# A change to a kernel

A Trainium2 kernel in Tile for eight cores. Each change is traced through the code before it is run; then its result is given, and at the end why.

## The inputs

From the reference program:

~~~python
D_MODEL = 1024
BATCH = 1
SEQ = 512
DEPTH = 1
D_MIX = D_MODEL
CONV_CH = D_MIX // 2
CONV_GROUPS = 8
CONV_K = 3
ATT_HEADS = 8
ATT_W = D_MIX - CONV_CH
HEAD_DIM = ATT_W // ATT_HEADS
Q_BLOCK = 128
PROJ_COLS = 3 * CONV_CH + 3 * ATT_W + ATT_HEADS
PEER_HEADS = 8
N_KEYS = 128
N_EXPERTS = N_KEYS * N_KEYS
PEER_TOPK = 16
D_KEY = 256
TOKEN_CHUNK = 128
EPS = 1e-6
kernel_name = "hymba_conv_fox_peer_adaln_block"
_drawn_inputs = setup_float32
def setup_float32(seed: int = 0) -> dict:
    key = jax.random.key(0)
    ks = jax.random.split(key, 17)
    nrm = jax.random.normal
    f32 = jnp.float32
    return {
        "x": nrm(ks[0], (BATCH, SEQ, D_MODEL), f32),
        "c": nrm(ks[1], (BATCH, D_MODEL), f32),
        "w_ada": nrm(ks[2], (DEPTH, D_MODEL, 6 * D_MODEL), f32) * (0.5 * D_MODEL ** -0.5),
        "b_ada": 0.01 * nrm(ks[3], (DEPTH, 6 * D_MODEL), f32),
        "norm1_g": 1.0 + 0.02 * nrm(ks[4], (DEPTH, D_MODEL), f32),
        "w_in": nrm(ks[5], (DEPTH, D_MODEL, PROJ_COLS), f32) * D_MODEL ** -0.5,
        "b_fgate": jax.random.uniform(ks[6], (DEPTH, ATT_HEADS), f32, 1.0, 4.0),
        "conv_w": nrm(ks[7], (DEPTH, CONV_K, CONV_CH), f32) * CONV_K ** -0.5,
        "q_norm_g": 1.0 + 0.02 * nrm(ks[8], (DEPTH, HEAD_DIM), f32),
        "k_norm_g": 1.0 + 0.02 * nrm(ks[9], (DEPTH, HEAD_DIM), f32),
        "w_out": nrm(ks[10], (DEPTH, D_MIX, D_MODEL), f32) * D_MIX ** -0.5,
        "norm2_g": 1.0 + 0.02 * nrm(ks[11], (DEPTH, D_MODEL), f32),
        "w_peer_q": nrm(ks[12], (DEPTH, D_MODEL, PEER_HEADS * D_KEY), f32) * D_MODEL ** -0.5,
        "sub_keys_1": nrm(ks[13], (DEPTH, N_KEYS, D_KEY // 2), f32) * (D_KEY // 2) ** -0.5,
        "sub_keys_2": nrm(ks[14], (DEPTH, N_KEYS, D_KEY // 2), f32) * (D_KEY // 2) ** -0.5,
        "expert_u": nrm(ks[15], (DEPTH, N_EXPERTS, D_MODEL), f32) * D_MODEL ** -0.5,
        "expert_v": nrm(ks[16], (DEPTH, N_EXPERTS, D_MODEL), f32) * 0.5,
    }
def setup_float32(seed=0):
    import zlib
    import numpy as np
    out = dict(_drawn_inputs(seed))
    spreads = {}
    factors = {'b_ada': 3.659,
     'norm1_g': 4.715,
     'q_norm_g': 64.0,
     'k_norm_g': 64.0,
     'norm2_g': 39.632,
     'b_fgate': 16.799}
    for name, (base, spread) in spreads.items():
        noise = np.random.default_rng([zlib.crc32(name.encode()), seed]).standard_normal(out[name].shape)
        drawn = base * np.exp(spread * noise) if base else spread * noise
        out[name] = __import__('jax').numpy.asarray(drawn.astype(out[name].dtype))
    for name, factor in factors.items():
        out[name] = (out[name] * factor).astype(out[name].dtype)
    return out
def setup_inputs():
    return {k: jnp.asarray(v).astype(jnp.bfloat16) for k, v in setup_float32(0).items()}
~~~

## The kernel

This version passes the check below. Parts that the changes do not touch are left out, as marked.

~~~python
from concourse import mybir
import concourse.bass as bass
F = mybir.dt.float32
B = mybir.dt.bfloat16
U = mybir.dt.uint16
A = mybir.AluOpType
ACT = mybir.ActivationFunctionType
AX = mybir.AxisListType
NS = mybir.DependencyClass.NoSync
SH = ("core_a", "core_b", "hbm")
NEG = -3.0e38
EPS = 1e-6
def input_shard_spec():
    return {
        "w_ada": (None, None, SH),
        "b_ada": (None, SH),
        "b_fgate": (None, SH),
        "conv_w": (None, None, SH),
        "expert_u": (None, SH, None),
        "expert_v": (None, SH, None),
    }
def kernel(tc, ins, outs):
    nc = tc.nc
    V, S, P, T, D = nc.vector, nc.scalar, nc.gpsimd, nc.tensor, nc.sync
# ... lines 25 to 27 left out
    with tc.sbuf_pool(name="sb", bufs=1) as sb:
# ... lines 29 to 33 left out
        def st(shape, dt, name, tag=None, bufs=None, pool=None):
            kw = {}
            if bufs:
                kw["bufs"] = bufs
            return (pool or cur[0]).tile(shape, dt, name=name, tag=tag or name, **kw)
        def pt(shape, dt, name, tag, bufs):
            return cps_[0].tile(shape, dt, name=name, tag=tag, bufs=bufs)
        def gate(dma, mm, cls=mybir.DependencyClass.Sync):
            tc.add_manual_dep(dma.ins, mm.ins.name,
                              mybir.DependencyInfo(cls, mybir.DependencyReason.DATA),
                              reason="issue order")
# ... lines 45 to 48 left out
        PARTS = [(0, 0, 16), (1, 0, 16), (2, 0, 16), (3, 0, 8), (3, 8, 8)]
# ... lines 50 to 56 left out
        P.affine_select(out=identf[:], in_=onesf[:], compare_op=A.is_equal, fill=0.0, base=0,
                        pattern=[[-1, 128]], channel_multiplier=1)
# ... lines 59 to 70 left out
        xn = [xbig[:, 2048 * i : 2048 * i + 2048].rearrange("p (a d) -> p a d", a=2) for i in range(2)]
        xT = xbig[:, 4096:8192].rearrange("p (k t) -> p k t", t=512)
        vec = st([32, 128], B, "vec")
        n2v = st([8, 128], B, "n2v")
        S.dma_start(out=vec[0:8, :], in_=ins["c"][0, :].rearrange("(k p) -> k p", p=128))
# ... lines 76 to 78 left out
        P.dma_start(out=vec[16:22, :], in_=ins["b_ada"][0, :].rearrange("(k p) -> k p", p=128))
        P.dma_start(out=vec[8:16, :], in_=ins["norm1_g"][0, :].rearrange("(k p) -> k p", p=128))
# ... lines 81 to 86 left out
        for w in range(2):
            win_t = win[w][:, :, 0:192].rearrange("p k (j c) -> p k j c", c=64)
            js = slice(3 - 3 * w, 6 - 3 * w)
            if w == 0:
                D.dma_start(out=wfg[:], in_=ins["w_in"][0, :, bass.ds(pid + 3072, 1)].rearrange("(k p) c -> p (k c)", p=128))
            if w == 0:
                for k in range(8):
                    D.dma_start(out=win_t[:, k, :, :], in_=win_v[:, k, js, bass.ds(pid * 64, 64)])
            else:
                for j in range(3):
                    D.dma_start(out=win_t[:, :, j, :], in_=win_v[:, :, j, bass.ds(pid * 64, 64)])
        gq = st([64, 1], B, "gq")
        gk = st([64, 1], B, "gk")
# ... lines 100 to 102 left out
        P.dma_start(out=gq[:], in_=ins["q_norm_g"][0, :].rearrange("(p o) -> p o", o=1))
        P.dma_start(out=gk[:], in_=ins["k_norm_g"][0, :].rearrange("(p o) -> p o", o=1))
        P.dma_start(out=bfg[:], in_=ins["b_fgate"][:, :].to_broadcast([128, 1]))
        cmask = st([128, 128], B, "cmask")
        P.memset(cmask[:], 0.0)
        P.affine_select(out=cmask[:], in_=cmask[:], compare_op=A.is_ge, fill=-1.0e30, base=0,
                        pattern=[[-1, 128]], channel_multiplier=1)
        Ut = st([128, 128], F, "Ut")
        P.affine_select(out=Ut[:], in_=onesf[:], compare_op=A.is_ge, fill=0.0, base=0,
                        pattern=[[1, 128]], channel_multiplier=-1)
        iotaI = st([128, 128, 16], B, "iotaI")
        P.iota(iotaI[:], pattern=[[1, 128], [0, 16]], base=0, channel_multiplier=0,
               allow_small_or_imprecise_dtypes=True)
        bmask = st([128, 8, 16], B, "bmask")
        P.memset(bmask[:], 1.0)
        P.affine_select(out=bmask[:], in_=bmask[:], compare_op=A.is_ge, fill=0.0, base=0,
                        pattern=[[-16, 8], [0, 16]], channel_multiplier=1)
        P.affine_select(out=bmask[:], in_=bmask[:], compare_op=A.is_ge, fill=0.0, base=15,
                        pattern=[[16, 8], [0, 16]], channel_multiplier=-1)
        self_ = st([128, 16], F, "self_")
        selb = st([128, 16], B, "selb")
        cur[0] = early_pool
        qT = st([128, 512], F, "qT")
        kT = st([128, 512], F, "kT")
        V.memset(qT[64:68, :], 1.0)
        blk = st([128, 128], B, "blk")
        P.memset(blk[:], 0.0)
# ... lines 130 to 133 left out
        P.affine_select(out=nsel[:], in_=nsel[:], compare_op=A.is_equal, fill=0.0, base=-64,
                        pattern=[[-1, 4]], channel_multiplier=1)
        rsel = st([8, 2, 128], B, "rsel")
        P.memset(rsel[:], 1.0)
        P.affine_select(out=rsel[:], in_=rsel[:], compare_op=A.is_ge, fill=0.0, base=-4,
                        pattern=[[-2, 2], [0, 128]], channel_multiplier=1)
        P.affine_select(out=rsel[:], in_=rsel[:], compare_op=A.is_ge, fill=0.0, base=5,
                        pattern=[[2, 2], [0, 128]], channel_multiplier=-1)
# ... lines 142 to 148 left out
        isc = S.activation(sce[:], sce[:], ACT.Exp, scale=-1.0)
        V.tensor_scalar(sce[:], sce[:], 1.0, None, A.add)
        V.reciprocal(sce[:], sce[:])
        V.tensor_tensor(sc32[:], sce[:], vf[:, 0:8], A.mult)
# ... lines 153 to 158 left out
                imp = T.matmul(mps[:, i, :], lhsT=wada[:, kt, 128 * i : 128 * i + 128], rhs=sc2[:, kt, :],
                         start=(kt == 0), stop=(kt == 7))
        vps2 = pt([128, 32], B, "vps2", "b", 1)
        T.transpose(vps2[:, 0:22], vec[0:22, :], identb[0:22, 0:22])
        V.tensor_copy(vf[:, 8:22], vps2[:, 8:22])
        mod0 = st([128, 6], F, "mod0")
        mods = st([128, 6], F, "mods")
        V.tensor_tensor(mod0[:], mps[:, :, 0], vf[:, 16:22], A.add)
        imods = V.tensor_tensor(mods[:], mod0[:], mps[:, :, 1], A.add)
        coll = tc.collective(
            replica_groups=G8,
            shared_outs=[modall[:], yrecv[:], h2all[:]] + [t[:] for t in Gr + yr + finr],
            sems=17,
        )
        with coll as cc:
            cc.remote_dma_broadcast_einops(modall[:], mods[:], remote_sem=cc.sems[0], repeat="R p f -> S p R f")
            cc.wait_inc(cc.sems[0], 16, acquire=[modall[:]])
            mv = modall[:].rearrange("p r i -> p (r i)")
            sh1, sc1, g1 = mv[:, 0:8], mv[:, 8:16], mv[:, 16:24]
            sh2, scl2, g2 = mv[:, 24:32], mv[:, 32:40], mv[:, 40:48]
            ssx = st([128, 4], F, "ssx")
            xsq = st([128, 2, 1024], B, "xsq")
            for i in range(4):
                x_i = xn[i // 2][:, i % 2, :]
                gate(S.activation(xsq[:, i % 2, :], x_i, ACT.Square, accum_out=ssx[:, i : i + 1]), isc, NS)
            for i in range(4):
                tp = pt([128, 8, 128], B, "xtp", "eu"[i % 2], 1)
                for kt in range(8):
                    xt = T.transpose(tp[:, kt, :], xn[i // 2][:, i % 2, kt * 128 : kt * 128 + 128], identb[:])
                    gate(xt, imp, NS)
                gate(V.tensor_copy(xT[:, :, i * 128 : i * 128 + 128], tp[:]), imods, NS)
            warm = pt([128, 512], F, "warm", "b", 1)
            for i in range(14):
                gate(T.matmul(warm[:, 0:128], lhsT=identb[:], rhs=onesb[:], start=True, stop=True), xt, NS)
            def rsqrt_small(dst, src, mean, nm, newton, after=None):
                a = st(list(src.shape), F, nm + "a")
                r0 = st(list(src.shape), F, nm + "r")
                t0 = st(list(src.shape), F, nm + "t")
                first = V.tensor_scalar(a[:], src, mean, EPS, A.mult, A.add)
                if after is not None:
                    gate(first, after, NS)
                S.activation(r0[:], a[:], ACT.Ln)
                if not newton:
                    return S.activation(dst, r0[:], ACT.Exp, scale=-0.5)
                S.activation(r0[:], r0[:], ACT.Exp, scale=-0.5)
                V.tensor_tensor(t0[:], r0[:], r0[:], A.mult)
                V.tensor_tensor(t0[:], t0[:], a[:], A.mult)
                V.tensor_scalar(t0[:], t0[:], -0.5, 1.5, A.mult, A.add)
                V.tensor_tensor(dst, t0[:], r0[:], A.mult)
                return a
            A1 = st([128, 8], F, "A1")
            A2 = st([128, 8], F, "A2", pool=sb)
            ia1 = V.scalar_tensor_tensor(A1[:], sc1, 1.0, vf[:, 8:16], A.add, A.mult)
            eun = st([128, 16, 1024], B, "eun", tag="big1", pool=sb)
            eu_v = ins["expert_u"][0, :, :].rearrange("(k p) d -> p k d", p=128)
            for q in range(8):
                gate(D.dma_start(out=eun[:, 2 * q : 2 * q + 2, :], in_=eu_v[:, 2 * q : 2 * q + 2, :]), ia1)
            wout = st([128, 8, 1024], B, "wout", tag="wout", pool=sb)
            D.dma_start(out=wout[0:64, :, :], in_=ins["w_out"][0, 0:512, :].rearrange("(s p) d -> p s d", p=64))
            D.dma_start(out=wout[64:128, :, :], in_=ins["w_out"][0, 512:1024, :].rearrange("(s p) d -> p s d", p=64))
            gate(P.dma_start(out=cw[:], in_=ins["conv_w"][0, :, :].rearrange("k p -> p k")), ia1)
            gate(P.dma_start(out=n2v[:], in_=ins["norm2_g"][0, :].rearrange("(k p) -> k p", p=128)), ia1)
            gate(P.dma_start(out=skn[:, 0, :], in_=ins["sub_keys_1"][0, :, :]), ia1)
            gate(P.dma_start(out=skn[:, 1, :], in_=ins["sub_keys_2"][0, :, :]), ia1)
            sh1b = st([128, 8, 8], B, "sh1b")
            P.memset(sh1b[:], 0.0)
            sh1w = sh1b[:, :, 0:4].rearrange("p k (a b) -> p k a b", b=2)
            sh1c = sh1.unsqueeze(2).to_broadcast([128, 8, 2])
            V.tensor_copy(sh1w[:, :, :, 0], sh1c)
            ilo = V.tensor_tensor(sh1w[:, :, :, 1], sh1c, sh1w[:, :, :, 0], A.subtract)
            rinv = st([128, 4], F, "rinv")
            va = rsqrt_small(rinv[:], ssx[:], 1.0 / 1024, "rx", True)
            rowc = st([128, 4, 4], F, "rowc")
            rowb = st([128, 4, 8], B, "rowb")
            V.tensor_tensor(rowc[:, :, 0], va[:], rinv[:], A.mult)
            V.tensor_copy(rowc[:, :, 1], rowc[:, :, 0])
            V.tensor_scalar(rowc[:, :, 2], va[:], 64.0 * EPS, None, A.mult)
            V.tensor_copy(rowc[:, :, 3], rinv[:])
            V.tensor_copy(rowb[:, :, 0:2], rowc[:, :, 0:2])
            V.tensor_tensor(rowb[:, :, 2:4], rowc[:, :, 0:2], rowb[:, :, 0:2], A.subtract)
            rb2 = rowb[:, :, 4:8].rearrange("p i (a b) -> p i a b", b=2)
            V.tensor_copy(rb2[:, :, :, 0], rowc[:, :, 2:4])
            V.tensor_tensor(rb2[:, :, :, 1], rowc[:, :, 2:4], rb2[:, :, :, 0], A.subtract)
            NC = (193, 192)
            def fold(w):
                for kt in range(8):
                    hi = w0s[:, 0, kt, :] if w == 0 else w1s[:, kt, 64:256]
                    S.activation(hi, win[w][:, kt, :], ACT.Copy, scale=A1[:, kt : kt + 1])
                    if w == 0:
                        los = [(w0s[:, 1, kt, :], hi, win[0][:, kt, :])]
                    else:
                        los = [(w1s[:, kt, 0:64], w1s[:, kt, 64:128], win[1][:, kt, 0:64]),
                               (w1s[:, kt, 256:384], w1s[:, kt, 128:256], win[1][:, kt, 64:192])]
                    for lo, h, src in los:
                        V.scalar_tensor_tensor(lo, src, A1[:, kt : kt + 1], h, A.mult, A.subtract)
            def proj_qk(kts):
                for kt in kts:
                    for h in range(2):
                        T.matmul(psQK[:], lhsT=w0s[:, h, kt, 0:128], rhs=xT[:, kt, :],
                                 start=(kt == 0 and h == 0), stop=False, skip_group_check=True)
                        for i in range(4):
                            T.matmul(psVF[:, i, :], lhsT=xT[:, kt, i * 128 : i * 128 + 128],
                                     rhs=w0s[:, h, kt, 128:193],
                                     start=(kt == 0 and h == 0 and i == 0), stop=False, skip_group_check=True)
            def proj_conv(kts):
                for kt in kts:
                    for h in range(2):
                        T.matmul(psZ[:], lhsT=w1s[:, kt, 128 * h + 128 : 128 * h + 256], rhs=xT[:, kt, :],
                                 start=(kt == 0 and h == 0), stop=False)
                    T.matmul(psC[:], lhsT=w1s[:, kt, 0:128], rhs=xT[:, kt, :], start=(kt == 0), stop=(kt == 7), skip_group_check=True)
            def shift(w, tag):
                a = pt([128, 193], F, "shps", tag, 1)
                for kt in range(8):
                    T.matmul(a[0:8, 0 : NC[w]], lhsT=sh1b[:, kt, :], rhs=win[w][:, kt, :], start=(kt == 0), stop=(kt == 7))
                n = NC[w]
                b = st([8, 2, 193], B, f"shw{w}")
                S.activation(b[:, 0, 0:n], a[0:8, 0:n], ACT.Copy)
                V.tensor_tensor(b[:, 1, 0:n], a[0:8, 0:n], b[:, 0, 0:n], A.subtract)
                return b
            def eu_transpose(et, tag, nb, dve, after=None):
                tpe = pt([128, 8, 128], B, "tpe", tag, nb)
                for kt in range(8):
                    T.transpose(tpe[:, kt, :], eun[:, et, kt * 128 : kt * 128 + 128], identb[:])
                dst = euT[et // 8][:, et % 8, :, :]
                ie = V.tensor_copy(dst, tpe[:]) if dve else S.activation(dst, tpe[:], ACT.Copy)
                if after is not None:
                    gate(ie, after, NS)
            euT = [None, st([128, 8, 8, 128], B, "euT1", pool=sb, tag="eut1")]
            P.tensor_copy(win[0][:, :, 192], wfg[:])
            psQK = pt([128, 512], F, "psQK", "a", 2)
            psVF = pt([128, 4, 65], F, "psVF", "a", 2)
            psZ = pt([128, 512], F, "psZ", "d", 2)
            psC = pt([128, 512], F, "psC", "d", 2)
            fold(0)
            fold(1)
            spm_cm.__exit__(None, None, None)
            order = tc.manual_schedule(engines={mybir.EngineType.SP, mybir.EngineType.PE})
            order.__enter__()
            proj_qk(range(3))
            rps = pt([8, 512], F, "rps", "b", 1)
            for i in range(4):
                T.matmul(rps[:, 128 * i : 128 * i + 128], lhsT=rowb[:, i, :], rhs=identb[:], start=True, stop=True)
            rowv = st([8, 512], B, "rowv")
            S.activation(rowv[:], rps[:], ACT.Copy)
            proj_qk(range(3, 5))
            shw0 = shift(0, "c")
            proj_qk(range(5, 7))
            proj_qk(range(7, 8))
            for h in range(2):
                T.matmul(psQK[:], lhsT=shw0[:, h, 0:128], rhs=rowv[:], start=False, stop=(h == 1), skip_group_check=True)
            for h in range(2):
                for i in range(4):
                    T.matmul(psVF[:, i, :], lhsT=rowv[:, 128 * i : 128 * i + 128], rhs=shw0[:, h, 128:193],
                             start=False, stop=(h == 1), skip_group_check=True)
            hp = tc.high_priority(offset=260)
            hp.__enter__()
            psN = pt([128, 512], F, "psN", "u", 1)
            qsq = st([128, 512], B, "qsq")
            rq = st([128, 512], F, "rq")
            gkf = st([64, 1], F, "gkf")
            gqk = st([64, 1], F, "gqk")
            P.tensor_scalar(gkf[:], gk[:], 0.125, None, A.mult)
            P.tensor_tensor(gqk[:], gq[:], gkf[:], A.mult)
            T.matmul(psN[:], lhsT=rsel[:, 0, :], rhs=rowv[:], start=True, stop=False, skip_group_check=True)
            HV = [slice(0, 256), slice(256, 512)]
            for hv in HV:
                S.activation(qsq[:, hv], psQK[:, hv], ACT.Square)
            zf = st([128, 4], F, "zf")
            lf = st([128, 2, 4], F, "lf")
            l0 = lf[:, 0, :]
            V.tensor_tensor(zf[:], psVF[:, :, 64], rinv[:], A.mult)
            V.tensor_tensor(zf[:], zf[:], bfg[:].to_broadcast([128, 4]), A.add)
            V.scalar_tensor_tensor(l0, zf[:], -1.0, zf[:], A.mult, A.min)
            vb = st([128, 4, 64], B, "vb")
            V.tensor_tensor(vb[:], psVF[:, :, 0:64], rinv[:].unsqueeze(2).to_broadcast([128, 4, 64]), A.mult)
            proj_conv(range(1))
            for hv in HV:
                T.matmul(psN[:, hv], lhsT=blk[:], rhs=qsq[:, hv], start=False, stop=True, skip_group_check=True)
            shw1 = shift(1, "e")
            for q, hv in enumerate(HV):
                S.activation(rq[:, hv], psN[:, hv], ACT.Ln, scale=1.0 / 64)
                S.activation(rq[:, hv], rq[:, hv], ACT.Exp, scale=-0.5)
                if q == 0:
                    S.activation(l0, l0, ACT.Exp)
                    S.activation(l0, l0, ACT.Ln, bias=1.0)
                    V.scalar_tensor_tensor(l0, zf[:], 0.0, l0, A.min, A.subtract)
                    V.memset(lf[:, 1, 0:1], 0.0)
                    for b in range(3):
                        V.tensor_tensor(lf[:, 1, b + 1 : b + 2], lf[:, 1, b : b + 1], lf[:, 0, b : b + 1], A.add)
                V.tensor_tensor(kT[0:64, hv], psQK[64:128, hv], rq[64:128, hv], A.mult)
                V.scalar_tensor_tensor(qT[0:64, hv], psQK[0:64, hv], gqk[:, 0:1], rq[0:64, hv], A.mult, A.mult)
            psW = pt([128, 128], F, "psW", "c", 1)
            T.matmul(psW[64:68, :], lhsT=lf[:, 0, :], rhs=Ut[:], start=True, stop=False)
            T.matmul(psW[64:68, :], lhsT=lf[:, 1, :], rhs=onesf[:], start=False, stop=True)
            for b in range(4):
                S.activation(kT[64:68, 128 * b : 128 * b + 128], psW[64:68, :], ACT.Copy, scale=nsel[64:68, b : b + 1])
            n2p = pt([128, 8], B, "n2p", "b", 1)
            T.transpose(n2p[:], n2v[:], identb[0:8, 0:8])
            V.tensor_copy(vf[:, 22:30], n2p[:])
            proj_conv(range(1, 4))
            rT = pt([128, 512], F, "rT", "b", 1)
            T.matmul(rT[:], lhsT=rsel[:, 1, :], rhs=rowv[:], start=True, stop=True)
            rinvT = st([128, 512], F, "rinvT")
            S.activation(rinvT[:], rT[:], ACT.Copy)
            pT = st([128, 4, 512], B, "pT")
            ysend = st([128, 8, 64], B, "ysend")
            s3 = pt([128, 512], F, "sps3", "a", 2)
            s20 = pt([128, 512], F, "sps2", "a", 2)
            s1 = pt([128, 256], F, "sps1", "e", 1)
            sps = [s20[:, 384:512], s1[:], s20[:, 0:384], s3[:]]
            pbs = {}
            def scores(i):
                n = 128 * (i + 1)
                T.matmul(sps[i], lhsT=qT[0:68, 128 * i : 128 * i + 128], rhs=kT[0:68, 0:n], start=True, stop=False,
                         skip_group_check=True)
                T.matmul(sps[i][:, n - 128 : n], lhsT=identb[:], rhs=cmask[:], start=False, stop=True,
                         skip_group_check=True)
            def softmax(i):
                n = 128 * (i + 1)
                nm = st([128, 1], F, "nm", bufs=2)
                V.tensor_reduce(nm[:], sps[i], AX.X, A.max, negate=True)
                pe = st([128, 512], F, "pe", bufs=2)
                zz = st([128, 1], F, "zz", bufs=2)
                S.activation(pe[:, 0:n], sps[i], ACT.Exp, bias=nm[:, 0:1], accum_out=zz[:])
                V.reciprocal(zz[:], zz[:])
                pb = st([128, 512], B, "pb", bufs=2)
                V.tensor_scalar(pb[:, 0:n], pe[:, 0:n], zz[:, 0:1], None, A.mult)
                pbs[i] = pb
            def probs_t(i):
                tp = pt([128, 4, 128], B, "tp", "b", 1)
                for j in range(i + 1):
                    T.transpose(tp[:, j, :], pbs[i][:, 128 * j : 128 * j + 128], identb[:])
                S.activation(pT[:, 0 : i + 1, 128 * i : 128 * i + 128], tp[:, 0 : i + 1, :], ACT.Copy)
            def values(i):
                for j in range(i + 1):
                    T.matmul(psY[64:128, 128 * i : 128 * i + 128], lhsT=vb[:, j, :],
                             rhs=pT[:, j, 128 * i : 128 * i + 128], start=(j == 0), stop=(j == i))
                yv = psY[64:128, 128 * i : 128 * i + 128].rearrange("p (r t) -> p r t", t=64)
                V.tensor_copy(ysend[64:128, 2 * i : 2 * i + 2, :], yv)
            scores(1)
            scores(3)
            softmax(1)
            softmax(3)
            proj_conv(range(4, 5))
            scores(2)
            scores(0)
            softmax(2)
            softmax(0)
            probs_t(1)
            psY = pt([128, 512], F, "psY", "c", 1)
            proj_conv(range(5, 8))
            for h in range(2):
                T.matmul(psZ[:], lhsT=shw1[:, h, 64:192], rhs=rowv[:], start=False, stop=(h == 1))
            for h in range(2):
                T.matmul(psC[0:64, :], lhsT=shw1[:, h, 0:64], rhs=rowv[:], start=False, stop=(h == 1),
                         skip_group_check=True)
            probs_t(3)
            values(1)
            cwf = st([64, 3], F, "cwf")
            P.tensor_copy(cwf[:], cw[:])
            z0 = st([64, 512], F, "z0")
            z1 = st([64, 512], F, "z1")
            c0 = st([64, 512], F, "c0")
            c1 = st([64, 512], F, "c1")
            za = st([64, 512], F, "za")
            V.tensor_tensor(z0[:], psZ[0:64, :], rinvT[0:64, :], A.mult)
            V.tensor_tensor(z1[:], psZ[64:128, :], rinvT[64:128, :], A.mult)
            P.tensor_tensor(z0[:], z0[:], z1[:], A.mult)
            V.tensor_tensor(c0[:], psC[0:64, :], rinvT[0:64, :], A.mult)
            V.tensor_tensor(c1[:], psC[64:128, :], rinvT[64:128, :], A.mult)
            P.tensor_tensor(c0[:], c0[:], c1[:], A.add)
            S.activation(za[:], z0[:], ACT.Copy, scale=cwf[:, 2:3])
            V.scalar_tensor_tensor(za[:, 1:512], z0[:, 0:511], cwf[:, 1:2], za[:, 1:512], A.mult, A.add)
            V.scalar_tensor_tensor(za[:, 2:512], z0[:, 0:510], cwf[:, 0:1], za[:, 2:512], A.mult, A.add)
            P.tensor_tensor(ysend[0:64, :, :].rearrange("p r t -> p (r t)"), za[:], c0[:], A.mult)
            probs_t(2)
            values(3)
            probs_t(0)
            values(2)
            values(0)
            hp.__exit__(None, None, None)
            eu_transpose(15, "u", 1, True)
            eu_transpose(14, "d", 2, False)
            cc.remote_dma_broadcast_einops(
                yrecv[:].rearrange("p r c -> p (r c)"), ysend[:].rearrange("p r t -> p (r t)"),
                remote_sem=cc.sems[1], rearrange="R p (S c) -> S p (R c)")
            cc.wait_inc(cc.sems[1], 16, acquire=[yrecv[:]])
            vpid = V.partition_id()
            xo = st([128, 8, 64], B, "xo", pool=sb)
            gate(V.tensor_copy(xo[:], xT[:, :, bass.ds(vpid * 64, 64)]), ilo, NS)
            euT[0] = st([128, 8, 8, 128], B, "euT0", pool=sb, tag="eut0")
            eu_transpose(13, "d", 2, False)
            eu_transpose(12, "u", 1, True)
            skT = st([128, 2, 128], F, "skT", pool=sb)
            skp = pt([128, 2, 128], B, "skp", "e", 1)
            for hf in range(2):
                T.transpose(skp[:, hf, :], skn[:, hf, :], identb[:])
            V.tensor_copy(skT[:], skp[:])
            eu_transpose(11, "d", 2, False)
            eu_transpose(10, "d", 2, True)
            V.tensor_reduce(self_[:], identf[:].rearrange("p (h t) -> p t h", t=16), AX.X, A.add)
            V.tensor_copy(selb[:], self_[:])
            V.scalar_tensor_tensor(A2[:], scl2, 1.0, vf[:, 22:30], A.add, A.mult)
            wq = st([128, 8, 2048], B, "wq", pool=sb, tag="big0")
            wq_v = ins["w_peer_q"][0, :, :].rearrange("(k p) c -> p k c", p=128)
            for q in range(4):
                D.dma_start(out=wq[:, q : q + 1, :], in_=wq_v[:, q : q + 1, :])
            early_cm.__exit__(None, None, None)
            late_cm = tc.sbuf_pool(name="late", bufs=1, reuse_waits="tile")
            cur[0] = late_cm.__enter__()
            ychk = st([128, 1], B, "ychk")
            iyr = P.tensor_copy(ychk[:], yrecv[:, 0, 0:1])
            for q in range(4, 8):
                gate(D.dma_start(out=wq[:, q : q + 1, :], in_=wq_v[:, q : q + 1, :]), iyr)
            hp = tc.high_priority(offset=300)
            hp.__enter__()
            psO = pt([128, 8, 64], F, "psO", "c", 1)
            for dt in range(8):
                for s in range(8):
                    ipo = T.matmul(psO[:, dt, :], lhsT=wout[:, s, dt * 128 : dt * 128 + 128],
                                  rhs=yrecv[:, s, :], start=(s == 0), stop=(s == 7))
            hp.__exit__(None, None, None)
            eu2 = {}
            def eu_early(et, tag, nb):
                tpe = pt([128, 8, 128], B, "tpe", tag, nb)
                for kt in range(8):
                    T.transpose(tpe[:, kt, :], eun[:, et, kt * 128 : kt * 128 + 128], identb[:])
                eu2[et] = tpe
            def eu_evac(et, eng, after):
                dst = euT[et // 8][:, et % 8, :, :]
                gate(V.tensor_copy(dst, eu2[et][:]) if eng is V else S.activation(dst, eu2[et][:], ACT.Copy), after, NS)
            eu_early(9, "u", 1)
            eu_early(8, "e", 1)
            hp = tc.high_priority(offset=300)
            hp.__enter__()
            x1 = st([128, 8, 64], F, "x1")
            xq = st([128, 8, 64], B, "xq")
            x1a = st([128, 8, 64], F, "x1a")
            psR = pt([128, 64], F, "psR", "b", 1)
            for b in range(2):
                hs = slice(4 * b, 4 * b + 4)
                V.tensor_tensor(x1[:, hs, :], psO[:, hs, :], g1[:, hs].unsqueeze(2).to_broadcast([128, 4, 64]), A.mult)
                ix1 = V.tensor_tensor(x1[:, hs, :], x1[:, hs, :], xo[:, hs, :], A.add)
                S.activation(xq[:, hs, :], x1[:, hs, :], ACT.Square)
                P.tensor_tensor(x1a[:, hs, :], x1[:, hs, :], A2[:, hs].unsqueeze(2).to_broadcast([128, 4, 64]), A.mult)
                for kt in range(4 * b, 4 * b + 4):
                    T.matmul(psR[:], lhsT=onesb[:], rhs=xq[:, kt, :], start=(kt == 0), stop=(kt == 7))
            r2 = st([128, 64], F, "r2")
            ir2 = rsqrt_small(r2[:], psR[:], 1.0 / 1024, "rh", False)
            h2f = st([128, 8, 64], F, "h2f")
            h2b = st([128, 8, 64], B, "h2b")
            for eng, hs, n in ((P, slice(5, 8), 3), (V, slice(0, 5), 5)):
                eng.tensor_tensor(h2f[:, hs, :], x1a[:, hs, :], r2[:].unsqueeze(1).to_broadcast([128, n, 64]), A.mult)
                ih2 = eng.tensor_tensor(h2b[:, hs, :], h2f[:, hs, :], sh2[:, hs].unsqueeze(2).to_broadcast([128, n, 64]), A.add)
            cc.remote_dma_broadcast_einops(
                h2all[:].rearrange("p r k t -> p r (k t)"), h2b[:].rearrange("p k t -> p (k t)"),
                remote_sem=cc.sems[2], repeat="R p f -> S p R f")
            cc.wait_inc(cc.sems[2], 16, acquire=[h2all[:]])
            hp.__exit__(None, None, None)
            eu_evac(9, V, ih2)
            eu_evac(8, S, ir2)
            eu_early(7, "d", 2)
            eu_early(6, "d", 2)
            eu_evac(7, V, ih2)
            eu_evac(6, S, ir2)
            h2chk = st([128, 1], B, "h2chk")
            iev = P.tensor_copy(h2chk[:], h2all[:, 0, 0, 0:1])
            qf = st([128, 2, 4, 8, 16], F, "qf")
            for b in range(2):
                psQ = pt([128, 4, 2, 64], F, "psQ", "a", 2)
                for c8 in range(8):
                    ct = b * 8 + c8
                    for kt in range(8):
                        T.matmul(psQ[:, c8 // 2, c8 % 2, :], lhsT=wq[:, kt, ct * 128 : ct * 128 + 128],
                                 rhs=h2b[:, kt, :], start=(kt == 0), stop=(kt == 7))
                for hf in range(2):
                    dst = qf[:, hf, :, 4 * b : 4 * b + 4, :].rearrange("p g h t -> p h g t")
                    src = psQ[:, :, hf, :].rearrange("p h (g t) -> p h g t", t=16)
                    if hf == 0:
                        V.tensor_copy(dst, src)
                    else:
                        S.activation(dst, src, ACT.Copy)
            def all_scores():
                for g in range(4):
                    for hf in range(2):
                        T.matmul(psS[g // 2][:, g % 2, hf, :], lhsT=qf[:, hf, g, :, :], rhs=skT[:, hf, :], start=True, stop=True)
            big = st([128, 16384], B, "big", pool=sb, tag="big0")
            gl = big[:, 0:8192].rearrange("p (e t) -> p e t", t=512)
            ev = st([128, 16, 1024], B, "ev", pool=sb, tag="big1")
            ev_v = ins["expert_v"][0, :, :].rearrange("(k p) d -> p k d", p=128)
            for q in range(8):
                gate(D.dma_start(out=ev[:, 2 * q : 2 * q + 2, :], in_=ev_v[:, 2 * q : 2 * q + 2, :]), iev)
            def expert_up(et):
                psA = pt([128, 8, 64], F, "psA", *(("c", 1) if et % 3 == 0 else ("a", 2)))
                for kt in range(8):
                    T.matmul(psA[:], lhsT=euT[et // 8][:, et % 8, kt, :], rhs=h2all[:, :, kt, :], start=(kt == 0), stop=(kt == 7))
                    if kt % 4 == 3:
                        yield
                S.activation(gl[:, et, :].rearrange("p (r t) -> p r t", t=64), psA[:], ACT.Gelu)
            Gs = st([128, 4, 8, 16, 16], B, "Gs", pool=sb, tag="wout")
            m3s, ohs = {}, {}
            def topk_scores(g):
                sc = psS[g // 2][:, g % 2, :, :]
                vv = st([128, 2, 16], F, "vv", bufs=2)
# ... lines 563 to 574 left out
                V.tensor_tensor(cd[:], vv[:, 0, :].unsqueeze(2).to_broadcast([128, 16, 16]),
                                vv[:, 1, :].unsqueeze(1).to_broadcast([128, 16, 16]), A.add)
                cdf = cd[:].rearrange("p a b -> p (a b)")
                cd2f = cd2[:].rearrange("p a b -> p (a b)")
# ... lines 579 to 598 left out
                for w in range(2):
                    V.tensor_tensor(eq[:, w, :, :], paf[:, w, :].unsqueeze(1).to_broadcast([128, 16, 16]),
                                    iotaI[:, 0:16, :], A.is_equal)
                    P.tensor_tensor(eq[:, w, :, :], eq[:, w, :, :],
                                    iif[:, w, :].unsqueeze(2).to_broadcast([128, 16, 16]), A.mult)
                V.tensor_scalar(ee[:], th[:], -1.0, 1.0, A.mult, A.add)
                V.reciprocal(ee[:], ee[:])
                V.scalar_tensor_tensor(ee[:], th[:], 1.0, ee[:], A.add, A.mult)
                V.tensor_reduce(ez[:], ee[:], AX.X, A.add)
                V.reciprocal(ez[:], ez[:])
                V.tensor_scalar(r3[:, 2, :], ee[:], ez[:, 0:1], None, A.mult)
                with nc.allow_low_precision(reason="indices below 128 are exact in bf16"):
                    V.tensor_reduce(r3[:, 0:2, :], eq[:].rearrange("p w a j -> p w j a"), AX.X, A.add)
                m3 = st([128, 3, 8, 16], B, "m3", bufs=2)
                V.tensor_tensor(m3[:], r3[:].unsqueeze(2).to_broadcast([128, 3, 8, 16]),
                                bmask[:].unsqueeze(1).to_broadcast([128, 3, 8, 16]), A.mult)
                m3s[g] = m3
            def topk_onehot(g):
                m3 = m3s[g]
                psI = pt([128, 3, 16], F, "psI", "b", 1)
                for w in range(3):
                    T.matmul(psI[:, w, :], lhsT=m3[:, w, :, :], rhs=selb[:], start=True, stop=True)
                iT = st([128, 3, 16], B, "iT", bufs=2)
                V.tensor_copy(iT[:], psI[:])
# ... lines 623 to 630 left out
                for t in range(8, 16):
                    S.activation(oh1[:, :, t], oh1[:, :, t], ACT.Copy, scale=iw[:, t - 8 : t - 7])
                ohs[g] = (oh1, oh2)
            def topk_scatter(g):
                oh1, oh2 = ohs[g]
                for q in range(4):
# ... lines 637 to 639 left out
                    for k in range(4):
                        t = q * 4 + k
                        T.matmul(psG[:, k, :], lhsT=oh2[:, :, t], rhs=oh1[:, :, t], start=True, stop=True)
                    dst = Gs[:, g, :, :, 4 * q : 4 * q + 4].rearrange("p r i t -> p (r i) t")
                    S.activation(dst, psG[:].rearrange("p t i -> p i t"), ACT.Copy)
                cc.remote_dma_broadcast_einops(
                    Gr[g][:].rearrange("p r i t -> p (r i t)"), Gs[:, g, :, :, :].rearrange("p r i t -> p (r i t)"),
                    remote_sem=cc.sems[3 + g], rearrange="R p (S c) -> S p (R c)")
                cc.wait_inc(cc.sems[3 + g], 16, acquire=[Gr[g][:]])
            ags = {}
            def gate_experts(i):
                g, t0, n = PARTS[i]
                ag = st([128, 16, 8, n], B, "ag", bufs=2)
                a = 16 * g + t0
                glv = gl.rearrange("p e (r t) -> p e r t", t=64)[:, :, :, a : a + n]
                grv = Gr[g][:].rearrange("p r e t -> p e r t")[:, :, :, t0 : t0 + n]
                nq = 4 if i == 0 else 2
                for q in range(nq):
                    es = slice(16 // nq * q, 16 // nq * (q + 1))
                    with tc.high_priority(offset=600):
                        last = V.tensor_tensor(ag[:, es, :, :], glv[:, es, :, :], grv[:, es, :, :], A.mult)
                ags[i] = ag, last
            def expert_down(i):
                g, t0, n = PARTS[i]
                ag = ags[i][0]
                vs = st([128, 8, 8, n], B, "vs", bufs=2)
                for b in range(2):
# ... lines 667 to 676 left out
                    else:
                        S.activation(vs[:, :, 4:8, :], src, ACT.Copy)
                cc.remote_dma_broadcast_einops(
                    yr[i][:].rearrange("p r c -> p (r c)"), vs[:].rearrange("p r d t -> p (r d t)"),
                    remote_sem=cc.sems[7 + i], rearrange="R p (S c) -> S p (R c)")
                cc.wait_inc(cc.sems[7 + i], 16, acquire=[yr[i][:]])
            def finish(i, after=None):
                g, t0, n = PARTS[i]
                a = 16 * g + t0
# ... lines 686 to 690 left out
                first = V.tensor_tensor(fv, psF[:], g2.unsqueeze(2).to_broadcast([128, 8, n]), A.mult)
                if after is not None:
                    gate(first, ags[after][1], NS)
                V.tensor_tensor(fv, fv, x1[:, :, a : a + n], A.add)
                yield
                psT = pt([8 * n, 128], F, "psT", "b", 1)
# ... lines 697 to 702 left out
                D.dma_start(out=dst, in_=finr[i][:])
            def run(main, *side):
                side = list(side)
                for _ in main:
                    if side and next(side[0], self_) is self_:
                        side.pop(0)
                for f in side:
                    for _ in f:
                        pass
            def chain(*gens):
                for f in gens:
                    yield from f
# ... lines 715 to 722 left out
            for k in range(1, 4):
                eu_transpose(7 - 2 * k, "u", 1, False)
                next(up[k])
                eu_transpose(6 - 2 * k, "e", 1, False)
                run(up[k])
            run(up[4])
# ... lines 729 to 743 left out
            run(dn[1], wait(4), topk_scatter(3))
            run(dn[2], wait(2), finish(0, after=2))
            gate_experts(3)
            run(dn[3], wait(2), finish(1, after=3))
            gate_experts(4)
            run(dn[4], wait(2), finish(2, after=4))
            run(finish(3))
            run(finish(4))
# ... lines 752 to 755 left out
~~~

## The check

Each version is built for the chip and then run in the instruction-level simulator with its race detector on. The run must end, and the outputs must be finite and agree with the reference within bounds. A version can fail by a data race, a semaphore race, a deadlock, NaN or inf, wrong values, a read of memory that it has not written, or a refusal by the build. The simulator fills memory that was never written with NaN and refuses most reads of bytes that still belong to an earlier tile. Tile gives a tile its slot at its first write; tiles of one tag take their slots in the order in which the code first writes them, while other ready work may be reordered; a deadlock over slots is found when the kernel is built.

## Change 1, to the kernel above

~~~diff
--- before.py
+++ after.py
@@ -227,7 +227,7 @@
             V.tensor_copy(sh1w[:, :, :, 0], sh1c)
             ilo = V.tensor_tensor(sh1w[:, :, :, 1], sh1c, sh1w[:, :, :, 0], A.subtract)
             rinv = st([128, 4], F, "rinv")
-            va = rsqrt_small(rinv[:], ssx[:], 1.0 / 1024, "rx", True)
+            va = rsqrt_small(rinv[:], ssx[:], 1.0 / 1024, "rx", True, after=ilo)
             rowc = st([128, 4, 4], F, "rowc")
             rowb = st([128, 4, 8], B, "rowb")
             V.tensor_tensor(rowc[:, :, 0], va[:], rinv[:], A.mult)
@@ -260,11 +260,13 @@
                             T.matmul(psVF[:, i, :], lhsT=xT[:, kt, i * 128 : i * 128 + 128],
                                      rhs=w0s[:, h, kt, 128:193],
                                      start=(kt == 0 and h == 0 and i == 0), stop=False, skip_group_check=True)
-            def proj_conv(kts):
+            def proj_z(kts):
                 for kt in kts:
                     for h in range(2):
                         T.matmul(psZ[:], lhsT=w1s[:, kt, 128 * h + 128 : 128 * h + 256], rhs=xT[:, kt, :],
                                  start=(kt == 0 and h == 0), stop=False)
+            def proj_c(kts):
+                for kt in kts:
                     T.matmul(psC[:], lhsT=w1s[:, kt, 0:128], rhs=xT[:, kt, :], start=(kt == 0), stop=(kt == 7), skip_group_check=True)
             def shift(w, tag):
                 a = pt([128, 193], F, "shps", tag, 1)
@@ -331,7 +333,7 @@
             V.scalar_tensor_tensor(l0, zf[:], -1.0, zf[:], A.mult, A.min)
             vb = st([128, 4, 64], B, "vb")
             V.tensor_tensor(vb[:], psVF[:, :, 0:64], rinv[:].unsqueeze(2).to_broadcast([128, 4, 64]), A.mult)
-            proj_conv(range(1))
+            proj_z(range(2))
             for hv in HV:
                 T.matmul(psN[:, hv], lhsT=blk[:], rhs=qsq[:, hv], start=False, stop=True, skip_group_check=True)
             shw1 = shift(1, "e")
@@ -346,7 +348,7 @@
                     for b in range(3):
                         V.tensor_tensor(lf[:, 1, b + 1 : b + 2], lf[:, 1, b : b + 1], lf[:, 0, b : b + 1], A.add)
                 V.tensor_tensor(kT[0:64, hv], psQK[64:128, hv], rq[64:128, hv], A.mult)
-                V.scalar_tensor_tensor(qT[0:64, hv], psQK[0:64, hv], gqk[:, 0:1], rq[0:64, hv], A.mult, A.mult)
+                iqt = V.scalar_tensor_tensor(qT[0:64, hv], psQK[0:64, hv], gqk[:, 0:1], rq[0:64, hv], A.mult, A.mult)
             psW = pt([128, 128], F, "psW", "c", 1)
             T.matmul(psW[64:68, :], lhsT=lf[:, 0, :], rhs=Ut[:], start=True, stop=False)
             T.matmul(psW[64:68, :], lhsT=lf[:, 1, :], rhs=onesf[:], start=False, stop=True)
@@ -355,11 +357,13 @@
             n2p = pt([128, 8], B, "n2p", "b", 1)
             T.transpose(n2p[:], n2v[:], identb[0:8, 0:8])
             V.tensor_copy(vf[:, 22:30], n2p[:])
-            proj_conv(range(1, 4))
+            proj_z(range(2, 6))
             rT = pt([128, 512], F, "rT", "b", 1)
             T.matmul(rT[:], lhsT=rsel[:, 1, :], rhs=rowv[:], start=True, stop=True)
             rinvT = st([128, 512], F, "rinvT")
             S.activation(rinvT[:], rT[:], ACT.Copy)
+            rinv2T = st([64, 512], F, "rinv2T")
+            P.tensor_tensor(rinv2T[:], rinvT[0:64, :], rinvT[0:64, :], A.mult)
             pT = st([128, 4, 512], B, "pT")
             ysend = st([128, 8, 64], B, "ysend")
             s3 = pt([128, 512], F, "sps3", "a", 2)
@@ -399,45 +403,42 @@
             scores(3)
             softmax(1)
             softmax(3)
-            proj_conv(range(4, 5))
+            proj_z(range(6, 8))
+            for h in range(2):
+                T.matmul(psZ[:], lhsT=shw1[:, h, 64:192], rhs=rowv[:], start=False, stop=(h == 1))
             scores(2)
             scores(0)
             softmax(2)
             softmax(0)
             probs_t(1)
             psY = pt([128, 512], F, "psY", "c", 1)
-            proj_conv(range(5, 8))
-            for h in range(2):
-                T.matmul(psZ[:], lhsT=shw1[:, h, 64:192], rhs=rowv[:], start=False, stop=(h == 1))
+            proj_c(range(0, 4))
+            probs_t(3)
+            values(1)
+            proj_c(range(4, 8))
             for h in range(2):
                 T.matmul(psC[0:64, :], lhsT=shw1[:, h, 0:64], rhs=rowv[:], start=False, stop=(h == 1),
                          skip_group_check=True)
-            probs_t(3)
-            values(1)
             cwf = st([64, 3], F, "cwf")
             P.tensor_copy(cwf[:], cw[:])
             z0 = st([64, 512], F, "z0")
-            z1 = st([64, 512], F, "z1")
             c0 = st([64, 512], F, "c0")
-            c1 = st([64, 512], F, "c1")
             za = st([64, 512], F, "za")
-            V.tensor_tensor(z0[:], psZ[0:64, :], rinvT[0:64, :], A.mult)
-            V.tensor_tensor(z1[:], psZ[64:128, :], rinvT[64:128, :], A.mult)
-            P.tensor_tensor(z0[:], z0[:], z1[:], A.mult)
-            V.tensor_tensor(c0[:], psC[0:64, :], rinvT[0:64, :], A.mult)
-            V.tensor_tensor(c1[:], psC[64:128, :], rinvT[64:128, :], A.mult)
-            P.tensor_tensor(c0[:], c0[:], c1[:], A.add)
+            V.tensor_tensor(z0[:], psZ[0:64, :], psZ[64:128, :], A.mult)
+            P.tensor_tensor(z0[:], z0[:], rinv2T[:], A.mult)
             S.activation(za[:], z0[:], ACT.Copy, scale=cwf[:, 2:3])
             V.scalar_tensor_tensor(za[:, 1:512], z0[:, 0:511], cwf[:, 1:2], za[:, 1:512], A.mult, A.add)
             V.scalar_tensor_tensor(za[:, 2:512], z0[:, 0:510], cwf[:, 0:1], za[:, 2:512], A.mult, A.add)
-            P.tensor_tensor(ysend[0:64, :, :].rearrange("p r t -> p (r t)"), za[:], c0[:], A.mult)
+            V.tensor_tensor(c0[:], psC[0:64, :], psC[64:128, :], A.add)
+            P.tensor_tensor(c0[:], c0[:], rinvT[0:64, :], A.mult)
+            eu_transpose(15, "u", 1, True)
             probs_t(2)
             values(3)
             probs_t(0)
             values(2)
             values(0)
+            V.tensor_tensor(ysend[0:64, :, :].rearrange("p r t -> p (r t)"), za[:], c0[:], A.mult)
             hp.__exit__(None, None, None)
-            eu_transpose(15, "u", 1, True)
             eu_transpose(14, "d", 2, False)
             cc.remote_dma_broadcast_einops(
                 yrecv[:].rearrange("p r c -> p (r c)"), ysend[:].rearrange("p r t -> p (r t)"),
@@ -445,7 +446,7 @@
             cc.wait_inc(cc.sems[1], 16, acquire=[yrecv[:]])
             vpid = V.partition_id()
             xo = st([128, 8, 64], B, "xo", pool=sb)
-            gate(V.tensor_copy(xo[:], xT[:, :, bass.ds(vpid * 64, 64)]), ilo, NS)
+            gate(V.tensor_copy(xo[:], xT[:, :, bass.ds(vpid * 64, 64)]), iqt, NS)
             euT[0] = st([128, 8, 8, 128], B, "euT0", pool=sb, tag="eut0")
             eu_transpose(13, "d", 2, False)
             eu_transpose(12, "u", 1, True)
@@ -454,8 +455,6 @@
             for hf in range(2):
                 T.transpose(skp[:, hf, :], skn[:, hf, :], identb[:])
             V.tensor_copy(skT[:], skp[:])
-            eu_transpose(11, "d", 2, False)
-            eu_transpose(10, "d", 2, True)
             V.tensor_reduce(self_[:], identf[:].rearrange("p (h t) -> p t h", t=16), AX.X, A.add)
             V.tensor_copy(selb[:], self_[:])
             V.scalar_tensor_tensor(A2[:], scl2, 1.0, vf[:, 22:30], A.add, A.mult)
@@ -478,6 +477,8 @@
                     ipo = T.matmul(psO[:, dt, :], lhsT=wout[:, s, dt * 128 : dt * 128 + 128],
                                   rhs=yrecv[:, s, :], start=(s == 0), stop=(s == 7))
             hp.__exit__(None, None, None)
+            eu_transpose(11, "d", 2, False)
+            eu_transpose(10, "d", 2, True)
             eu2 = {}
             def eu_early(et, tag, nb):
                 tpe = pt([128, 8, 128], B, "tpe", tag, nb)
~~~

### Trace

1. The diff, hunk by hunk.
 - a. `rsqrt_small(..., after=ilo)`: a NoSync edge on the first V instruction of `rx`.
 - b. `proj_conv` splits into `proj_z` (psZ) and `proj_c` (psC), both of tag "d".
 - c. `proj_z(range(2))` goes before psN's second part.
 - d. `iqt` names the qT write.
 - e. `proj_z(range(2, 6))`; new `rinv2T` [64,512] F, written on P.
 - f. `proj_z(range(6, 8))` and psZ's shift matmuls move ahead of `scores(2)`; `proj_c` in two halves around `probs_t(3)` and `values(1)`.
 - g. z1 and c1 go; V multiplies two halves of psZ and adds two halves of psC; scaling moves to P.
 - h. `eu_transpose(15, "u")` moves before `probs_t(2)`; the ysend product moves to V after `values(0)`.
 - i. The xo copy is gated by `iqt` instead of `ilo`.
 - j. `eu_transpose(11)` and `(10)` move after the psO matmuls.

2. Hunk a: can the edge close a cycle? `gate(first, after, NS)` puts `V.tensor_scalar(a[:], src, ...)` behind `ilo`. `ilo` reads `sh1c` from modall, whose chain is mods, broadcast, `wait_inc(cc.sems[0], 16)`. mods comes from mps and vf, not from rinv. Nothing ahead of `ilo` needs `va`, so the edge points forward only.

3. Hunks b, c, e and f: psZ's accumulation. The trips are kt 0,1, then 2..5, then 6,7, with h = 0,1 in each: 16 matmuls. `start=(kt == 0 and h == 0)` is true once, at the first. The shift pair then has `start=False`, with `stop=(h == 1)`. `shw1 = shift(1, "e")` stands before `proj_z(range(2, 6))`, so its bytes exist before the moved pair reads them, and rowv was written before `proj_qk(range(3, 5))`. psZ is [128,512] F, 2048 bytes, one bank; no other group shares it. The sum has the same 18 terms.

4. psC: `proj_c(range(0, 4))` starts at kt=0; `proj_c(range(4, 8))` continues and stops at kt=7; the pair into `psC[0:64, :]` adds with `start=False`. Between the halves PE runs `probs_t(3)` into tag "b" and `values(1)` into psY on "c". Does either clear psC's bits? The Trainium skill's PSUM page confines a first matmul's clearing to its own bank and quadrants, and psC owns its 2 KiB bank. The group survives the interruption.

5. Tag order. On "d", the printed first writes are now psZ, psC, then 14, 13, 11, 10, 7, 6; order is kept with two slots. psC's first write comes late, but its slot is the second of two and waits on nothing issued after it. On "u": psN, 15, 12, 9. Could tile 15 wait on a later PE instruction? Its slot frees after `S.activation(rq[:, hv], psN[:, hv], ACT.Ln, ...)`, which needs only psN matmuls issued before. Its evacuation is a V copy to euT[1], already allocated. On "b", the tp tiles keep the order 1, 3, 2, 0, each evacuated by `S.activation(pT...)`. No cycle appears.

6. Hunk j: tile 11 follows psO on PE, and psO waits on yrecv. yrecv depends on ysend, which depends on V, S, P and PE work all written earlier; neither tile 11 nor 10 is needed by it. `eu_early(9)`, "e" for 8, and 7, 6 on "d" follow the evacuations of 11 and 10. eun is replaced by `ev` under "big1" only afterwards; euT is read by `expert_up`, later still. The reads for tiles 11 and 10 are still ahead of the replacement.

7. Hunk i: `iqt` is bound on both loop trips, so the gate uses the hv = 256:512 write. It depends on psQK, gqk and rq, not on xo. xo is first read in the x1 addition. The edge is harmless.

8. Hunk e: `rinv2T` is `rinvT[0:64]` squared on P. Both operands are SBUF, which GpSimd may read. Its writer stands before its reader, and the reader's partitions 0:64 match. Its 2048 bytes per partition replace z1 and c1, 4096 bytes, so space shrinks.

9. Hunk g, arithmetic. Before: (psZ_lo·r)(psZ_hi·r), and psC_lo·r + psC_hi·r. After: psZ_lo·psZ_hi·r², and (psC_lo + psC_hi)·r. rsel[:, 1, :] is alike over all 128 columns, so rinvT has equal rows and the algebra holds.

10. Hunk g, operand legality: are the inputs allowed? `V.tensor_tensor(z0[:], psZ[0:64, :], psZ[64:128, :], A.mult)` has both tensor inputs in PSUM, as does `V.tensor_tensor(c0[:], psC[0:64, :], psC[64:128, :], A.add)`. The Trainium skill's PSUM page says a VectorE instruction may take at most one tensor input from PSUM; with two, trn2 reads the second as zeros and reports no error. Neither input is a pointer scalar, and neither instruction belongs to the exempt match pairs. The removed lines took one PSUM input and rinvT from SBUF each, so they met the rule.

11. Consequence under that rule: z0 = psZ_lo·0 = 0, za is 0 after the three taps, and c0 loses psC_hi. `ysend[0:64]` = za·c0 = 0 for every token. That is the whole convolution half of the mix; through yrecv and wout it removes half of the contraction in psO, then shifts x1, h2 and the top-k choices. The result is finite, so not NaN.

12. The remaining hunk, h: the ysend product on V reads za and c0, written by S, V and P earlier, with partitions 0:64, disjoint from `ysend[64:128]` written in `values`. The broadcast reads ysend after all of them, under tracked dependencies. No race follows.

13. Weighing: steps 2 to 9 and 12 close. Step 10 is met on every schedule. The rule it breaks reports no error on the chip, so the forecast is finite wrong values; a build refusal of the two-PSUM operand is the next likeliest form, and a simulator that does not model the limit would let the version pass.

Verdict before the run: it gives wrong values (chance of passing: 27 in 100).

### Result

The version was refused by the build.

~~~text
AssertionError: tensor_tensor: in0 and in1 cannot both be in PSUM; an instruction reads at most one non-scalar input from PSUM (copy one to SBUF first)
~~~

## Trying a fix

Step 10 of the trace found this fault. The message's in0 and in1 are psZ[0:64, :] and psZ[64:128, :] in the product into z0; the sum into c0 has the same form with psC. Each needs one half in SBUF first.

~~~diff
--- before.py
+++ after.py
@@ -425,10 +425,12 @@
             c0 = st([64, 512], F, "c0")
             za = st([64, 512], F, "za")
-            V.tensor_tensor(z0[:], psZ[0:64, :], psZ[64:128, :], A.mult)
+            S.activation(z0[:], psZ[64:128, :], ACT.Copy)
+            V.tensor_tensor(z0[:], psZ[0:64, :], z0[:], A.mult)
             P.tensor_tensor(z0[:], z0[:], rinv2T[:], A.mult)
             S.activation(za[:], z0[:], ACT.Copy, scale=cwf[:, 2:3])
             V.scalar_tensor_tensor(za[:, 1:512], z0[:, 0:511], cwf[:, 1:2], za[:, 1:512], A.mult, A.add)
             V.scalar_tensor_tensor(za[:, 2:512], z0[:, 0:510], cwf[:, 0:1], za[:, 2:512], A.mult, A.add)
-            V.tensor_tensor(c0[:], psC[0:64, :], psC[64:128, :], A.add)
+            S.activation(c0[:], psC[64:128, :], ACT.Copy)
+            V.tensor_tensor(c0[:], psC[0:64, :], c0[:], A.add)
             P.tensor_tensor(c0[:], c0[:], rinvT[0:64, :], A.mult)
             eu_transpose(15, "u", 1, True)
~~~

Each V instruction now has one PSUM input, and the float32 copies into z0 and c0 keep the algebra of step 9. No tile is added, because both tiles are updated in place at equal element positions. Tile orders the copy before its reader. The new risk is that ScalarE reads partitions 64:128 and writes 0:64. The larger one is that the refusal hid a later fault in the reordered transposes or in a left-out allocation. Chance of passing: 85 in 100.

The patched version passed the check.

The run confirms that the patched version builds and passes, with ScalarE reading partitions 64:128 and writing 0:64; it was not run on a chip. The patch removes the fault itself: no printed VectorE instruction of hunk g has two PSUM inputs any more. It gives up a small part of hunk g: each combination now needs a ScalarE copy before it, though still one VectorE instruction. The same copies could go on VectorE. Neither replacement was run without the other.

## Why change 1 failed

The deciding rule is in the message: the build allows an instruction at most one non-scalar PSUM input. The Trainium skill's PSUM page states the same limit for VectorE. The message does not name the call; the product into `z0` stands first in code order, so it is the likely one, and the sum into `c0` breaks the rule as well. Before the change each VectorE instruction on these halves paired one PSUM slice with `rinvT`, an SBUF tile, and the halves were combined on P from SBUF, which kept them legal.

On a chip. The build refuses this version, so no program exists and nothing reaches a chip.

The trace in hindsight. Step 10 found the right instructions and the right limit. Its remark that the removed lines each took one PSUM input and `rinvT` fits only the four removed VectorE lines; the removed P lines read SBUF tiles alone. Step 13 went wrong: from "reports no error", which is said of the hardware, it concluded that the check would see finite wrong values, and it ranked a refusal by the build second. That the builder leaves this limit unchecked was assumed, not shown. Both inputs are printed slices of one `pt` tile, so their memory is known when the call is made, and the stated check lists a refusal by the build among its failures; a limit visible in the call's own operands should have put a refusal first. Step 11's zeros were therefore never computed in any run.

Step 5 is incomplete: tag "u" also holds two earlier `xtp` tiles through `"eu"[i % 2]` and, among others, the later tiles 5, 3 and 1, and tag "b" also holds, among others, `vps2`, `warm`, `rps`, `n2p` and `rT` before the `tp` tiles. Neither omission makes a cycle, and the patched version, which keeps these orders, passed. Step 5 also calls `euT[1]` already allocated, which is false: a tile gets its slot at its first write, and the copy of tile 15 is the first printed write to `euT[1]`. The refusal does not turn on this. Two counts hold: 16 plus 2 matmuls on `psZ`, and 4096 bytes freed against 2048 added. The pass showed no second fault behind the refusal.

To carry over. When a change gives a VectorE instruction such as `tensor_tensor` new operands, count its tensor inputs in PSUM, leaving out pointer scalars. Where there are two, and the instruction does not belong to the exempt match pairs, expect the build to refuse the call, even though the hardware itself reports no error.
